# A change to a kernel

A Trainium2 kernel in raw Bass. Each change is traced through the code before it is run; then its result is given, and at the end why.

## The inputs

From the reference program:

~~~python
D_MODEL = 1024
BATCH = 1
SEQ = 512
DEPTH = 1
DEC_BATCH = 8
DEC_SEQ = 8
PAST_LEN = 2048
PAGE_SIZE = 128
CONV_DIM = 512
CONV_WIDTH = 31
N_HEADS = 8
QK_NOPE = 64
QK_ROPE = 32
QK_HEAD = QK_NOPE + QK_ROPE
V_HEAD = 64
Q_LORA = 384
KV_LORA = 256
ROPE_BASE = 10000.0
SCALE = QK_HEAD ** -0.5
Q_BLOCK = 128
D_FF = 2816
EPS = 1e-6
IN_SPLITS = (2 * CONV_DIM,
             2 * CONV_DIM + Q_LORA,
             2 * CONV_DIM + Q_LORA + KV_LORA,
             2 * CONV_DIM + Q_LORA + KV_LORA + QK_ROPE,
             2 * CONV_DIM + Q_LORA + KV_LORA + QK_ROPE + D_MODEL)
IN_COLS = 2 * CONV_DIM + Q_LORA + KV_LORA + QK_ROPE + 2 * D_MODEL
kernel_name = 'macaron_conv_mla_gated_hybrid_step'
~~~

The reference program's inputs, by name, type and shape:

~~~text
x_prompt: float32 [1, 512, 1024]
x_sample: float32 [8, 8, 1024]
cache_ckv: float32 [1, 160, 128, 256]
cache_kpe: float32 [1, 160, 128, 32]
state_conv: float32 [1, 8, 30, 512]
page_table: int32 [8, 16]
norm_ffn1: float32 [1, 1024]
ffn1_w_gu: float32 [1, 1024, 5632]
ffn1_w_down: float32 [1, 2816, 1024]
norm_mix: float32 [1, 1024]
w_in: float32 [1, 1024, 3744]
conv_w: float32 [1, 31, 512]
conv_b: float32 [1, 512]
conv_ln_g: float32 [1, 512]
conv_ln_b: float32 [1, 512]
w_conv_out: float32 [1, 512, 1024]
q_a_norm: float32 [1, 384]
w_uq: float32 [1, 384, 768]
kv_a_norm: float32 [1, 256]
w_uk: float32 [1, 256, 8, 64]
w_uv: float32 [1, 256, 8, 64]
q_head_norm: float32 [1, 96]
k_head_norm: float32 [1, 96]
w_attn_out: float32 [1, 512, 1024]
w_out: float32 [1, 1024, 1024]
norm_ffn2: float32 [1, 1024]
ffn2_w_gu: float32 [1, 1024, 5632]
ffn2_w_down: float32 [1, 2816, 1024]
~~~

## The kernel

This version passes the check below. Parts that the changes do not touch are left out, as marked.

~~~python
from contextlib import ExitStack
import numpy as np
import concourse.bass as bass
from concourse import mybir
F32 = mybir.dt.float32
F32R = mybir.dt.float32r
I32 = mybir.dt.int32
ALU = mybir.AluOpType
ACT = mybir.ActivationFunctionType
AX = mybir.AxisListType.X
ds = bass.ds
P = 128
D = 1024
KD = D // P
TP, NS, DS_ = 512, 8, 8
TS = NS * DS_
T = TP + TS
HALF = T // 2
PT_TILES = TP // P
NT = PT_TILES + 1
DFF = 2816
FT = DFF // P
DK = FT // 2
C = 512
CT = C // P
W = 31
PRE = W - 1
H, DN, DR, DV = 8, 64, 32, 64
DH = DN + DR
QL, KL = 384, 256
LAT = QL + KL + DR
LATC = -(-LAT // P)
PAST, PAGE = 2048, 128
NP = PAST // PAGE
SCALE = float(DH) ** -0.5
EPS = 1e-6
MASKED = -1e30
# ... lines 38 to 40 left out
HQ = H * DS_
HH = H // 2
KN, SQ = HH * DN, HH * DS_
KQ = KN + SQ
RAWS, HIS = 4, 2
G_FFN1, G_MIX, G_FFN2, G_CB, G_LG, G_LB, G_QA = 0, 8, 16, 24, 28, 32, 36
NG = G_QA + QL // P
CONVW = NG
NCOL = NG + CT * W
def constants():
    pos = np.concatenate([np.arange(TP), PAST + np.tile(np.arange(DS_), NS)]).astype(np.float32)
    inv = np.float32(10000.0) ** (-np.arange(0, DR, 2, dtype=np.float32) / np.float32(DR))
# ... lines 53 to 56 left out
    ident = np.eye(P, dtype=np.float32)
# ... lines 58 to 60 left out
    new = np.where((tok // DS_ == seq) & (tok % DS_ <= qq), 0.0, MASKED).astype(np.float32)
    return {"ident": ident, "causal": causal, "rope": rope, "new_mask": new}
def layer(nc, x_prompt, x_sample, cache_ckv, cache_kpe, state_conv, page_table, w, const, out):
    ctx = ExitStack()
    with ctx:
        lo_end = nc.sbuf_base
        cursor = [-(-lo_end // 64) * 64]
        def here(nbytes):
            at = cursor[0]
            cursor[0] += -(-nbytes // 32) * 32
            return at
        def place(name, shape, dt, at):
            return nc.alloc_sbuf_tensor_at(name, shape, dt, offset=at)
        def keep(name, shape, dt):
            return place(name, shape, dt, here(4 * int(np.prod(shape[1:]))))
        def sem(name):
            return ctx.enter_context(nc.semaphore(name))
# ... lines 78 to 83 left out
        ident = keep("ident", [P, P], F32)
# ... lines 85 to 101 left out
        XB = 4 * KD * T
# ... lines 103 to 114 left out
        S2 = S1 + 2 * XB + 4 * CT * T
        ext = place("ext", [P, CT, EXT], F32, S2)
        latT = place("latT", [P, LATC, T], F32, S2 + 4 * CT * EXT)
        lat = place("lat", [P, NT, LAT], F32, S2 + 4 * CT * EXT + 4 * LATC * T)
        LAT_AT = S2 + 4 * CT * EXT + 4 * LATC * T
        S3 = LAT_AT + 4 * NT * LAT
        w_uk = place("w_uk", [P, KL // P, H * DN], F32, S3)
        w_uv = place("w_uv", [P, KL // P, H * DV], F32, S3 + 4096)
# ... lines 123 to 126 left out
        w_uq = place("w_uq", [P, QL // P, H * DH], F32, W_AT)
        o_nat = place("o_nat", [P, NT, H * DV], F32, W_AT)
        assert W_AT + 4 * NT * H * DV <= nc.sbuf_usable_end, nc.sbuf_usable_end - W_AT
        q_nat = place("q_nat", [P, NT, H, DH], F32, A0)
        k_nat = place("k_nat", [P, NT, H, DH], F32, A0 + 15360)
        q_head = place("q_head", [P, PT_TILES, DH], F32, A0 + 30720)
        k_head = place("k_head", [P, PT_TILES, DH], F32, A0 + 32256)
        v_nat = place("v_nat", [P, PT_TILES, H * DV], F32, ring_at)
        qaT = [place(f"qaT{k}", [P, T], F32, at) for k, at in enumerate((tb_at, sumsq_at, S2 + 22656))]
        cT = place("cT", [P, KL // P, T], F32, S2 + 15104)
        c_new = place("c_new", [TS, KL], F32, kvg_at)
        head_ss = place("head_ss", [P, 2, NT, H], F32, S2 + 22048)
# ... lines 139 to 145 stand in the diff
        lat_ss = place("lat_ss", [P, 2, NT], F32, S2 + 26752)
        small = place("small", [P, 3, PT_TILES], F32, S2 + 26816)
        q_new = place("q_new", [TS, H, DH], F32, A0 + 16384)
        rope_rep = place("rope_rep", [TS, H, 4, DR], F32, A0 + 19456)
        qT_new = place("qT_new", [DN, H, TS], F32, A0 + 23552)
        kpeT_new = place("kpeT_new", [DR, TS], F32, A0 + 25600)
        w_ukT = place("w_ukT", [DN, H, KL], F32, S2 + 22656)
        q_pe = place("q_pe", [P, NS, 4, HQ], F32, ring_at)
        q_lat = place("q_lat", [P, KL // P, NS, H, DS_], F32, hi_at + 4 * DK * P)
        s_buf = place("s_buf", [P, 2, NP + 1, HQ], F32, S2 + 4 * CT * EXT)
        cT_hi = place("cT_hi", [P, 2, 2 * KL], F32R, S2 + 22656)
        cT_lo = place("cT_lo", [P, 2, 2 * KL], F32R, S2 + 26752)
        kq_hi = place("kq_hi", [P, KL // P, 2, SQ + KN + SQ], F32R, S2 + 30848)
        kq_lo = [place(f"kq_lo{k}", [P, 2, SQ + KN + SQ], F32R, at) for k, at in enumerate((S2 + 35968, ring_at + 8192))]
        o_all = [place(f"o_all{k}", [P, H, NS, DS_], F32, at) for k, at in enumerate((A0 + 33504, S2 + 38528))]
        assert S2 + 38528 + 4 * H * TS <= S3
        assert S2 + 35968 + 8 * (SQ + KN + SQ) <= S3 and 8192 + 8 * (SQ + KN + SQ) <= 2 * 4 * DK * P
        c_nat = place("c_nat", [P, 2, NP, KL], F32, A0)
# ... lines 164 to 167 left out
        kpe_nat = place("kpe_nat", [P, 2, NP, DR], F32, S3)
# ... lines 169 to 171 left out
        s_new = place("s_new", [TS, NS, H, DS_], F32, sumsq_at)
        o_lat = place("o_lat", [HQ, KL], F32, A0 + 35552)
# ... lines 174 to 176 left out
        ln_acc = place("ln_acc", [P, T], F32, S2)
        ln_stat = place("ln_stat", [P, T], F32, S2 + 4 * T)
        ln_tmp = place("ln_tmp", [P, 2, T], F32, S2 + 8 * T)
# ... lines 180 to 193 left out
        ps = ctx.enter_context(nc.psum_tensor("ps", [P, 8, 512], F32))
# ... lines 195 to 199 left out
        const_in = sem("const_in")
        x_in = sem("x_in")
        w_in_sem = [sem(f"w_arrived{r}") for r in range(RAWS)]
        w_hi_done, w_lo_done, w_used = sem("w_hi_done"), sem("w_lo_done"), sem("w_used")
        tr_done = sem("tr_done")
        unit_read = sem("unit_read")
        ones_done = sem("ones_done")
        x_done = sem("x_done")
        sq_done, acc_done = sem("sq_done"), sem("acc_done")
        xh_done, xl_done = sem("xh_done"), sem("xl_done")
        stat_done, var_done, inv_done, rstd_done = (sem(n) for n in ("stat_done", "var_done", "inv_done", "rstd_done"))
        silu_done, a_done, ah_done, al_done = (sem(n) for n in ("silu_done", "a_done", "ah_done", "al_done"))
        glu_sig, gate_sig = sem("glu_sig"), sem("gate_sig")
        conv_p_step, conv_s_step = sem("conv_p_step"), sem("conv_s_step")
        small_in, uq_in, late_in = sem("small_in"), sem("uq_in"), sem("late_in")
        filled = sem("filled")
        dve_step = sem("dve_step")
        act_step = sem("act_step")
        pool_step = sem("pool_step")
        ss_done, lat_inv, lat_root, lat_norm, kpe_done = (sem(n) for n in ("ss_done", "lat_inv", "lat_root", "lat_norm", "kpe_done"))
        q_roped, head_sq, head_red, q_gained, k_full, head_inv, head_root = (sem(n) for n in (
            "q_roped", "head_sq", "head_red", "q_gained", "k_full", "head_inv", "head_root"))
        ln_sum, ln_mean, ln_centred, ln_sq, ln_sumsq, ln_var, ln_eps, ln_inv, ln_root, ln_done = (sem(n) for n in (
            "ln_sum", "ln_mean", "ln_centred", "ln_sq", "ln_sumsq", "ln_var", "ln_eps", "ln_inv", "ln_root", "ln_done"))
        half_used, y_gated = sem("half_used"), sem("y_gated")
        masked, maxed, den_done = sem("masked"), sem("maxed"), sem("den_done")
# ... lines 226 to 232 stand in the diff
        q_hi_done, q_split = sem("q_hi_done"), sem("q_split")
        kpe_sq, kpe_red, kinv_done, kroot_done, new_copied, max_done, max_tr, diag_done, max_mm, shifted, p_done, p_summed, pages_used, lat_mm, lat_scaled, lat_tr, lat_read = (
            sem(n) for n in ("kpe_sq", "kpe_red", "kinv_done", "kroot_done", "new_copied", "max_done", "max_tr", "diag_done",
                             "max_mm", "shifted", "p_done", "p_summed", "pages_used", "lat_mm", "lat_scaled", "lat_tr", "lat_read"))
        soft_step = sem("soft_step")
        o_new_mm, oT_tr, oT_h, yh_done, yl_done, mh_done, ml_done, m_sum = (sem(n) for n in (
            "o_new_mm", "oT_tr", "oT_h", "yh_done", "yl_done", "mh_done", "ml_done", "m_sum"))
        new_stored = sem("new_stored")
        y_act, out_tr, out_read = sem("y_act"), sem("out_tr"), sem("out_read")
        rows_done = sem("rows_done")
        staged, head_tr, qT_done, kT_done, score_done, bias_done, exp_done, prob_tr, probT_done, pv_done, o_done = (sem(n) for n in (
            "staged", "head_tr", "qT_done", "kT_done", "score_done", "bias_done", "exp_done", "prob_tr", "probT_done", "pv_done", "o_done"))
        state_in, ext_done, stored = (sem(n) for n in ("state_in", "ext_done", "stored"))
# ... lines 246 to 278 left out
        def load_chunk(sp, n, r, src, k0, k1, col, width, wait=True):
# ... lines 280 to 282 left out
            dst = w_rawbuf[:, r, 0:(k1 - k0) * width].rearrange("p (k c) -> p k c", c=width)
# ... lines 284 to 292 left out
        def split_lo(pool, n, r, size):
            pool.wait_ge(w_hi_done, n + 1)
            for c in range(4):
                part = slice(c * size // 4, (c + 1) * size // 4)
                ins = pool.tensor_tensor(w_lobuf[:, r, part], w_rawbuf[:, r, part],
                                         w_hibuf[:, r % HIS, part].bitcast(F32), ALU.subtract)
            ins.then_inc(w_lo_done, 1)
        def product(pe, r, s, kts, hi, lo, width=P, w0=0, first=True, last=True, wait_k=None):
            for i, k in enumerate(kts):
# ... lines 302 to 306 left out
                for j, (a, b) in enumerate(((wh, hi), (wh, lo), (wl, hi))):
                    for h in range(2):
                        mm = pe.matmul(ps[0:width, 2 * s + h, 0:HALF], a, b[:, k, h * HALF:(h + 1) * HALF],
# ... lines 310 to 323 left out
        def at(s, t):
            return (s, t) if isinstance(s, int) else (None, t)
# ... lines 326 to 345 left out
        def _(sp):
# ... lines 347 to 356 left out
            def load_merge(i):
                n = n_merge + i
                sp.wait_ge(w_used, n - (RAWS - 1))
                dst = w_rawbuf[:, n % RAWS, 0:KD * P].rearrange("p (k c) -> p k c", c=P)
                src, t = wc if i < KD // 2 else wo, 2 * (i % (KD // 2))
# ... lines 362 to 385 left out
            sp.dma_start(w_uk[:, :, :], w["w_uk"][0].rearrange("(k p) h d -> p k (h d)", p=P)).then_inc(small_in, 16)
# ... lines 387 to 394 left out
            for s in range(NS):
                sp.dma_start(out["conv_s"][0, s, PRE - DS_:PRE, :], u_rows[s * DS_:(s + 1) * DS_, 1, :]).then_inc(stored, 16)
            sp.dma_start(out["conv_s"][0, :, 0:PRE - DS_, :], state_conv[0, :, DS_:PRE, :]).then_inc(stored, 16)
# ... lines 398 to 403 left out
            sp.dma_start(gk[:, :], w["k_head_norm"][0:1, :].broadcast_to([P, DH])).then_inc(late_in, 16)
            sp.dma_start(new_mask[:, :, :], const["new_mask"]).then_inc(late_in, 16)
            sp.wait_ge(kpe_done, 1)
            sp.wait_ge(lat_norm, NT)
            lc = lat[:, 0:PT_TILES, QL:QL + KL]
            sp.dma_start(out["ckv_p"][0, 0].rearrange("(i p) c -> p i c", p=P), lc).then_inc(stored, 16)
            sp.dma_start(out["kpe_p"][0, 0].rearrange("(i p) c -> p i c", p=P), lat[:, 0:PT_TILES, QL + KL:LAT]).then_inc(stored, 16)
            sp.dma_start(out["ckv_s"][0].rearrange("s t c -> (s t) c"), lat[0:TS, PT_TILES, QL:QL + KL]).then_inc(stored, 16)
            sp.dma_start(out["kpe_s"][0].rearrange("s t c -> (s t) c"), lat[0:TS, PT_TILES, QL + KL:LAT]).then_inc(stored, 16)
# ... lines 413 to 436 stand in the diff
                for b in range(2):
                    load_pages(i * 2 + b, b, i * 8 + 4 * (b - 2))
            sp.wait_ge(page_mm, NS * NP)
            for t in range(2, KD):
# ... lines 441 to 459 left out
        def _(pool):
# ... lines 461 to 480 left out
            def link(ins):
                steps[0] += 1
                ins.then_inc(pool_step, 1)
                pool.wait_ge(pool_step, steps[0])
            pool.wait_ge(unit_read, q_rows + NT)
            pool.memset(lat_ss[:, :, :], 1.0).then_inc(filled, 1)
            pool.memset(head_ss[:, :, :, :], 1.0).then_inc(filled, 1)
# ... lines 488 to 491 left out
            for i in range(NT):
# ... lines 493 to 495 left out
                pool.tensor_copy(k_nat[0:n, i, :, DN:DH], lat[0:n, i, None, QL + KL:LAT].broadcast_to([n, H, DR])).then_inc(k_full, 1)
            pool.wait_ge(k_full, NT)
            pool.wait_ge(late_in, 32)
            link(pool.tensor_tensor(gqk[:, :], gqk[:, :], gk[:, :], ALU.mult))
            for i in range(NT):
# ... lines 501 to 504 left out
                pool.tensor_tensor(q_nat[0:n, i], q_nat[0:n, i], gqk[0:n, None, :].broadcast_to([n, H, DH]), ALU.mult)\
                    .then_inc(q_gained, 1)
            pool.wait_ge(q_gained, NT)
            pool.wait_ge(pv_done, H)
            pool.memset(q_pe[:, :, :, :], 0.0).then_inc(filled, 1)
            pool.wait_ge(filled, 4)
            pool.wait_ge(ready_new, 1)
            pool.wait_ge(prep_mm, 2)
            pool.memset(s_buf[TS:P, :, NP, :], MASKED).then_inc(loop_free, 1)
# ... lines 514 to 520 stand in the diff
                pool.tensor_tensor(ta[:, 0:NP * DR], k, k, ALU.mult).then_inc(kpe_sq, 1)
            sequences(pool, squares)
            for t in range(1, KD):
                n = n_merge + t
                split_lo(pool, n, n % RAWS, KD * P)
# ... lines 526 to 532 left out
        def _(act):
# ... lines 534 to 538 left out
            act.dma_start(ident[:, :], const["ident"]).then_inc(const_in, 16)
            act.dma_start(causal[:, :], const["causal"]).then_inc(const_in, 16)
            act.dma_start(rope[:, :, :, :], const["rope"]).then_inc(const_in, 16)
            act.dma_start(kvg[:, :], w["kv_a_norm"][0:1, :].broadcast_to([P, KL])).then_inc(const_in, 16)
            act.dma_start(gqk[:, :], w["q_head_norm"][0:1, :].broadcast_to([P, DH])).then_inc(const_in, 16)
            def x_parts(v, t, c, gain, x_hi=x_hi):
                act.wait_ge(x_done, t + (KD * v + 1))
                if v or not isinstance(t, int) or t >= 2:
                    act.wait_ge(acc_done, t + (KD * v - 1))
                tile = xT[:, ds(t, 1), :]
                act.activation(sq[:, c % 2:c % 2 + 1, :], tile, ACT.Square).then_inc(sq_done, 1)
                act.activation(x_hi[:, ds(t, 1), :], tile, ACT.Copy, scale=cols[:, ds(t + gain, 1)]).then_inc(xh_done, 1)
# ... lines 551 to 619 left out
            def link(ins):
                steps[0] += 1
                ins.then_inc(act_step, 1)
                act.wait_ge(act_step, steps[0])
# ... lines 624 to 638 left out
            for i in range(NT):
                n = P if i < PT_TILES else TS
                for m, src in enumerate((q_nat, k_nat)):
# ... lines 642 to 646 left out
                    for b in range(2):
# ... lines 648 to 650 left out
                        act.activation(sq[0:n, b, 0:4 * DH].rearrange("p (h d) -> p h d", d=DH), src[0:n, i, 4 * b:4 * b + 4, :], ACT.Square)\
                            .then_inc(head_sq, 1)
            act.wait_ge(head_inv, 1)
            act.activation(head_ss[:, :, :, :], head_ss[:, :, :, :], ACT.Sqrt).then_inc(head_root, 1)
            def pT_copy(h):
                for g, (b0, b1, bank) in enumerate(GROUPS):
                    act.wait_ge(prob_tr, h * 3 + (g + 1))
                    if g == 0 and not (isinstance(h, int) and h == 0):
                        act.wait_ge(pv_done, h)
                    act.activation(probT[:, b0:b1, :], ps[:, bank, 0:(b1 - b0) * P].rearrange("p (b k) -> p b k", k=P), ACT.Copy)\
                        .then_inc(probT_done, 1)
# ... lines 662 to 668 left out
            def q_copy(h):
                act.wait_ge(head_tr, h + 1)
                if not (isinstance(h, int) and h == 0):
                    act.wait_ge(score_done, h * PT_TILES)
                act.activation(qT[:, :], ps[0:DH, 0, :], ACT.Copy).then_inc(qT_done, 1)
# ... lines 674 to 680 left out
                q_copy(h + 2)
                pT_copy(h)
                exps(h + 1)
            pT_copy(H - 2)
# ... lines 685 to 691 stand in the diff
            act.wait_ge(prep_lat, 1)
            queries_hi(0, 0)
            def pages_hi(n, b):
                act.wait_ge(ct_tr, n + 1)
                act.activation(cT_hi[:, b, :], ps[:, b, :], ACT.Copy).then_inc(ct_hi, 1)
            def soft_act(r, b):
                act.wait_ge(kinv_done, r + 1)
                act.activation(k_inv[:, :, :], k_inv[:, :, :], ACT.Sqrt).then_inc(kroot_done, 1)
                act.activation(s_buf[0:TS, b, NP, :], s_new[:, ds(r, 1), :, :].rearrange("p s h q -> p (s h q)"), ACT.Copy).then_inc(new_copied, 1)
# ... lines 701 to 705 left out
            def kpe_copy(s, g):
                act.wait_ge(pe_tr, s * 4 + (g + 1))
                if not (isinstance(s, int) and s == 0 and g < 2):
                    act.wait_ge(pe_scored, s * 4 + (g - 1))
                act.activation(kpeT[:, g % 2, :], ps[:, PEB, 4 * HQ:4 * HQ + P], ACT.Copy).then_inc(pe_copied, 1)
            def act_seq(s, b, uses, prev, nxt):
                soft = soft_act(s - 1, 1 - b) if prev else None
                for pp in range(NP // 2):
# ... lines 714 to 717 left out
                    for u in range(2):
# ... lines 719 to 721 left out
                        act.activation(s_buf[:, b, t, :].rearrange("p (g c) -> p g c", g=2), ps[:, n:n + 2, s_cols(b)], ACT.Copy).then_inc(scores_copied, 1)
                        for part in ln_parts(s, t):
                            act.activation(ln_stat[:, part * THIRD:(part + 1) * THIRD], ps[:, n + part % 2, KQ:KQ + THIRD], ACT.Copy, scale=1.0 / C)\
# ... lines 725 to 727 left out
                        act.activation(sq[:, u, 0:H * DN].rearrange("p (g c) -> p g c", g=2), ps[:, n:n + 2, k_cols(b)], ACT.Square).then_inc(page_sq, 1)
# ... lines 729 to 786 left out
        def _(pe):
            pe.wait_ge(const_in, 13 * 16)
            pe.transpose(ps[:, 7, 0:NG], gain_rows[:, :], ident[0:NG, 0:NG])
            for c in range(CT):
                tr = pe.transpose(ps[:, 7, NG + c * W:NG + (c + 1) * W], conv_rows[:, c * P:(c + 1) * P], ident[0:W, 0:W])
            tr.then_inc(tr_done, 1)
            pe.wait_ge(x_in, 80)
            for t in range(KD):
# ... lines 795 to 798 left out
                for i in range(NT):
                    n = P if i < PT_TILES else TS
                    c = (i % PT_TILES) * P
                    tr = pe.transpose(ps[:, 2 * (t % 4) + i // PT_TILES, c:c + n],
# ... lines 803 to 812 left out
            def sums(v):
                pe.wait_ge(acc_done, KD * (v + 1))
                pe.wait_ge(ones_done, 1)
                for b in range(3):
                    mm = pe.matmul(stat[:, b, :], ones[:, :], sumsq[:, b * (T // 3):(b + 1) * (T // 3)], start=True, stop=True)
# ... lines 818 to 851 left out
            rows = NS // 2 * PRE
            for b in range(2):
                for c in range(CT):
                    tr = pe.transpose(ps[:, 2 * s + b, c * rows:(c + 1) * rows],
# ... lines 856 to 866 left out
            for c in range(CT):
                pe.transpose(ps[0:PRE, 2 * s, c * P:(c + 1) * P], ext[:, c, TP:TP + PRE], ident[:, :])
                tr = pe.transpose(ps[0:TS, 2 * s + 1, c * P:(c + 1) * P], u_new[:, c, :], ident[:, :])
# ... lines 870 to 877 left out
            for i in range(NT):
# ... lines 879 to 882 left out
                for c in range(LATC):
                    k = min(P, LAT - c * P)
                    tr = pe.transpose(ps[0:n, 2 * s + c // 4, (c % 4) * P:(c % 4) * P + k], latT[0:k, c, i * P:i * P + n], ident[0:k, 0:k])
                tr.then_inc(tr_done, 1)
            four_gates(KD, q_gate2)
            for i in range(NT):
# ... lines 889 to 893 left out
                for c in range((QL + KL) // P):
                    tr = pe.transpose(ps[:, 2 * s + c // 4, (c % 4) * P:(c % 4) * P + n], lat[0:n, i, c * P:(c + 1) * P], ident[0:n, 0:n])
                tr.then_inc(tr_done, 1)
# ... lines 897 to 899 left out
            for i in range(NT):
# ... lines 901 to 904 left out
                for b in range(2):
                    for k in range(QL // P):
                        mm = pe.matmul(ps[0:n, 2 * s + b, 0:QL], qaT[k][:, i * P:i * P + n], w_uq[:, k, b * QL:(b + 1) * QL],
                                       start=k == 0, stop=k == QL // P - 1)
                mm.then_inc(rows_done, 1)
                s = (q + 1) % 4
                pe.wait_ge(unit_read, q - 2)
                for b, wt in enumerate((w_uk, w_uv)[0:1 if i == PT_TILES else 2]):
                    for k in range(KL // P):
                        mm = pe.matmul(ps[0:n, 2 * s + b, :], cT[:, k, i * P:i * P + n], wt[:, k, :], start=k == 0, stop=k == 1)
                mm.then_inc(rows_done, 1)
            def head_transposes(h):
                pe.wait_ge(staged, h + 1)
                if not (isinstance(h, int) and h < 3):
                    pe.wait_ge(o_done, h - 2)
                for i in range(PT_TILES):
                    pe.transpose(ps[0:DH, 0, i * P:(i + 1) * P], q_head[:, i, :], ident[:, :])
                    tr = pe.transpose(ps[0:DH, 1, i * P:(i + 1) * P], k_head[:, i, :], ident[:, :])
                tr.then_inc(head_tr, 1)
            def scores(h):
                pe.wait_ge(qT_done, h + 1)
                pe.wait_ge(kT_done, h + 1)
                if not (isinstance(h, int) and h == 0):
                    pe.wait_ge(exp_done, h * PT_TILES)
# ... lines 929 to 935 stand in the diff
                    if g == 2:
                        pe.wait_ge(probT_done, h * 3 + 1)
                    elif not (isinstance(h, int) and h == 0):
                        pe.wait_ge(probT_done, h * 3)
                    for b in range(b0, b1):
# ... lines 941 to 946 stand in the diff
                    pe.wait_ge(o_done, h)
                for g, (b0, b1, _) in enumerate(GROUPS):
                    pe.wait_ge(probT_done, h * 3 + (g + 1))
                    for b in range(b0, b1):
                        i, k = blocks[b]
                        mm = pe.matmul(ps[:, 0, i * DV:(i + 1) * DV], probT[:, b, :], v_nat[:, k, ds(h * DV, DV)], start=k == 0, stop=k == i)
                mm.then_inc(pv_done, 1)
# ... lines 954 to 957 left out
            scores(1)
            head_transposes(2)
            values(0)
            with pe.Fori(1, H - 2) as h:
# ... lines 962 to 999 stand in the diff
                    for k in range(2):
                        c = (2 * u + k) * P
                        tr = pe.transpose(ps[:, pp % 2, c:c + P], c_nat[:, b, 2 * pp + u, k * P:(k + 1) * P], ident[:, :])
                tr.then_inc(ct_tr, 1)
            def soft_pe(r, b):
                pe.wait_ge(const_in, 13 * 16)
                pe.wait_ge(max_done, r + 1)
                pe.transpose(ps[0:HQ, 7, 0:P], mx[:, :], ident[:, :]).then_inc(max_tr, 1)
# ... lines 1008 to 1012 left out
                for t in range(NP):
                    mm = pe.matmul(ps[0:HQ, 7, 0:KL], s_buf[:, b, t, :], c_nat[:, b, t, :], start=t == 0, stop=False)
                    if t % 4 == 3:
                        mm.then_inc(pages_used, 1)
                pe.matmul(ps[0:HQ, 7, 0:KL], s_buf[0:TS, b, NP, :], c_new[:, :], start=False, stop=False)
                pe.wait_ge(p_summed, r + 1)
                pe.matmul(ps[0:HQ, 7, KL:KL + 1], den_sum[:, :], ones[:, 0:1], start=False, stop=False)
                pe.matmul(ps[0:HQ, 7, KL:KL + 1], s_buf[0:TS, b, NP, :], ones[0:TS, 0:1], start=False, stop=True).then_inc(lat_mm, 1)
                yield
                pe.wait_ge(const_in, 13 * 16)
                pe.wait_ge(lat_scaled, r + 1)
                for k in range(2):
# ... lines 1025 to 1031 stand in the diff
                    .then_inc(pe_tr, 1)
            def kpe_scores(s, g):
                pe.wait_ge(pe_copied, s * 4 + (g + 1))
                pe.matmul(ps[:, PEB, 0:4 * HQ], kpeT[:, g % 2, :], q_pe[:, ds(s, 1), :, :].rearrange("p s j n -> p (s j n)"), start=True, stop=True)\
                    .then_inc(pe_scored, 1)
            def pe_seq(s, b, uses, prev, nxt):
                soft = soft_pe(s - 1, 1 - b) if prev else None
                for pp in range(NP // 2):
                    g = pp // 2
                    if pp + 1 < NP // 2:
                        transpose_pair(s, b, uses, pp + 1)
                    elif nxt:
# ... lines 1044 to 1049 stand in the diff
                            pe.wait_ge(ct_lo, s * (NP // 2) + (pp + 1))
                        if t == 0:
                            pe.wait_ge(q_split, s + 1)
                        if not (isinstance(s, int) and s == 0 and t < 2):
                            pe.wait_ge(page_sq, s * NP + (t - 1))
# ... lines 1055 to 1059 left out
                        for k in range(2):
                            c = (2 * u + k) * P
                            hi, lo = cT_hi[:, pp % 2, c:c + P], cT_lo[:, pp % 2, c:c + P]
                            for j, (a, m) in enumerate(((hi, kq_hi[:, k]), (hi, kq_lo[k]), (lo, kq_hi[:, k]))):
                                for half in range(2):
                                    mm = pe.matmul(ps[:, page_banks(t) + half, 0:KQ], a, m[:, half, cols],
# ... lines 1066 to 1076 stand in the diff
                n = n_merge + i0 + t // 2
                pe.wait_ge(w_lo_done, n + 1)
                product(pe, n % RAWS, s, range(CT), hi, lo, w0=(t % 2) * CT, wait_k=wait_k).then_inc(w_used if t % 2 else half_used, 1)
            def y_product(t):
                if t >= 3:
# ... lines 1082 to 1099 left out
            for h in range(H):
                for k in range(2):
                    mm = pe.matmul(ps[0:TS, 6, h * DV:(h + 1) * DV], o_all[k][:, h].rearrange("p s q -> p (s q)"), w_uv[:, k, h * DV:(h + 1) * DV],
                                   start=k == 0, stop=k == 1)
            mm.then_inc(o_new_mm, 1)
# ... lines 1105 to 1107 left out
            for c in range(CT):
                s = (q_o + c) % 4
                pe.wait_ge(y_gated, min(KD, KD - 2 + c))
                for i in range(NT):
                    n = P if i < PT_TILES else TS
                    c0 = (i % PT_TILES) * P
                    tr = pe.transpose(ps[:, 2 * s + i // PT_TILES, c0:c0 + n], o_nat[0:n, i, c * P:(c + 1) * P], ident[0:n, 0:n])
# ... lines 1115 to 1125 left out
            for t in range(KD):
                if t >= 4:
                    pe.wait_ge(out_read, t - 3)
                for i in range(NT):
                    n = P if i < PT_TILES else TS
                    c = (i % PT_TILES) * P
                    tr = pe.transpose(ps[0:n, 2 * (t % 4) + i // PT_TILES, c:c + P], xT[:, t, i * P:i * P + n], ident[:, :])
                tr.then_inc(out_tr, 1)
        @block.vector
        def _(dve):
# ... lines 1136 to 1195 left out
            rows = NS // 2 * PRE
            for c in range(CT):
                for b in range(2):
                    cp = dve.tensor_copy(hist[:, c, b * NS // 2:(b + 1) * NS // 2, 0:PRE],
                                         ps[:, 2 * s + b, c * rows:(c + 1) * rows].rearrange("p (s t) -> p s t", t=PRE))
            cp.then_inc(unit_read, 1)
            def tap(ct, k, done):
                src = ext[:, ds(ct, 1), ds(k, TP)]
                dst = y[:, ds(ct, 1), 0:TP]
# ... lines 1205 to 1246 left out
            for c in range(LATC):
                rows = min(P, LAT - c * P)
# ... lines 1249 to 1268 left out
            def link(ins):
                steps[0] += 1
                ins.then_inc(dve_step, 1)
                dve.wait_ge(dve_step, steps[0])
# ... lines 1273 to 1341 left out
            def stage(h):
                for m, (dst, src) in enumerate(((q_head, q_nat), (k_head, k_nat))):
                    inv = head_ss[:, m, 0:PT_TILES, ds(h, 1)].broadcast_to([P, PT_TILES, DH])
                    ins = dve.tensor_tensor(dst[:, :, :], src[:, 0:PT_TILES, ds(h, 1), :].rearrange("p i h d -> p i (h d)"), inv, ALU.mult)
# ... lines 1346 to 1351 left out
            def maxima(h):
                for i in range(PT_TILES):
                    dve.wait_ge(score_done, h * PT_TILES + (i + 1))
                    blk = ps[:, 2 + i, i * P:(i + 1) * P]
                    dve.tensor_tensor(blk, blk, causal[:, :], ALU.add).then_inc(masked, 1)
# ... lines 1357 to 1360 left out
                dve.tensor_scalar(small[:, 1, :], small[:, 0, :], -SCALE, None, ALU.mult).then_inc(bias_done, 1)
            def inverse_sums(h):
                dve.wait_ge(exp_done, h * PT_TILES + PT_TILES)
                if not (isinstance(h, int) and h == 0):
                    dve.wait_ge(o_done, h)
                dve.reciprocal(den_inv[:, :], small[:, 2, :]).then_inc(den_done, 1)
            def outputs(h):
                dve.wait_ge(pv_done, h + 1)
                dve.wait_ge(den_done, h + 1)
                dst = o_nat[:, 0:PT_TILES, ds(h * DV, DV)]
                src = ps[:, 0, 0:PT_TILES * DV].rearrange("p (i d) -> p i d", d=DV)
                dve.tensor_tensor(dst, src, den_inv[:, :, None].broadcast_to([P, PT_TILES, DV]), ALU.mult).then_inc(o_done, 1)
# ... lines 1373 to 1386 left out
            stage(3)
            outputs(0)
            with dve.Fori(1, H - 3) as h:
                step(h)
# ... lines 1391 to 1423 stand in the diff
                for k in range(2):
                    q = q_lat[:, k, ds(s, 1), :, :].rearrange("p s (g h) q -> p g (s h q)", g=2)
                    ins = dve.tensor_tensor(kq_lo[k][:, :, q_cols_of(b)], q, kq_hi[:, k, :, q_cols_of(b)].bitcast(F32), ALU.subtract)
# ... lines 1427 to 1437 stand in the diff
            SOFT = 5
            def soft_dve(r, b):
                def own(ins, k):
                    ins.then_inc(soft_step, 1)
                    dve.wait_ge(soft_step, r * SOFT + k)
                dve.wait_ge(kpe_sq, r + 1)
                dve.tensor_reduce(kpe_ss[:, :], ta[:, 0:NP * DR].rearrange("p (t d) -> p t d", d=DR), AX, ALU.add).then_inc(kpe_red, 1)
                dve.wait_ge(kpe_red, r + 1)
                dve.wait_ge(page_red, (r + 1) * NP)
                own(dve.tensor_tensor(k_inv[:, :, :], page_ss[:, :, :], kpe_ss[:, :, None].broadcast_to([P, NP, H]), ALU.add), 1)
                own(dve.tensor_scalar(k_inv[:, :, :], k_inv[:, :, :], 1.0 / DH, EPS, ALU.mult, ALU.add), 2)
# ... lines 1449 to 1452 left out
                sv = s_buf[:, b, 0:NP, :].rearrange("p t (h q) -> p (t h) q", q=DS_)
                own(dve.tensor_tensor(sv, sv, k_inv[:, :, :].rearrange("p t h -> p (t h)")[:, :, None].broadcast_to([P, NP * H, DS_]), ALU.mult), 3)
# ... lines 1455 to 1459 left out
                dve.tensor_scalar(diag[:, :], ident[0:HQ, 0:HQ], top[:, :], None, ALU.mult).then_inc(diag_done, 1)
# ... lines 1461 to 1463 left out
                dve.tensor_tensor(s_buf[:, b, 0:NP, :], s_buf[:, b, 0:NP, :], m.broadcast_to([P, NP, HQ]), ALU.subtract)
# ... lines 1465 to 1467 left out
                dve.tensor_reduce(den_sum[:, :], s_buf[:, b, 0:NP, :].rearrange("p t n -> p n t"), AX, ALU.add).then_inc(p_summed, 1)
# ... lines 1469 to 1471 left out
                dve.tensor_scalar(o_lat[:, :], ps[0:HQ, 7, 0:KL], inv_den[:, :], None, ALU.mult).then_inc(lat_scaled, 1)
                yield
                dve.wait_ge(lat_tr, r + 1)
                for k in range(2):
                    ins = dve.tensor_copy(o_all[k][:, :, ds(r, 1), :].rearrange("p h s q -> p h (s q)"),
# ... lines 1477 to 1479 left out
            def channel_sum(c):
# ... lines 1481 to 1485 left out
                dve.tensor_tensor(ln_acc[:, :], y[:, 0, :] if c == 1 else ln_acc[:, :], y[:, c, :], ALU.add).then_inc(ln_sum, 1)
# ... lines 1487 to 1491 left out
            def square_sum(c):
# ... lines 1493 to 1495 left out
                else:
                    dve.wait_ge(ln_sumsq, c)
                    dve.tensor_tensor(ln_acc[:, :], ln_acc[:, :], ln_tmp[:, c % 2, :], ALU.add).then_inc(ln_sumsq, 1)
            def ln_inverse(h):
                part = ln_stat[:, h * HALF:(h + 1) * HALF]
                dve.wait_ge(ln_var, 3)
                dve.tensor_scalar(part, part, EPS, None, ALU.add).then_inc(ln_eps, 1)
                dve.wait_ge(ln_eps, h + 1)
                dve.reciprocal(part, part).then_inc(ln_inv, 1)
            def ln_scale(c):
                dve.wait_ge(ln_root, 1)
                dve.tensor_tensor(y[:, c, :], y[:, c, :], ln_stat[:, :], ALU.mult).then_inc(ln_done, 1)
# ... lines 1508 to 1510 left out
            def late_tap(k):
                tap(CT - 1, k, k + AT_LOOP if not isinstance(k, int) or k else None)
            def dve_seq(s, b, uses, prev, nxt):
                soft = soft_dve(s - 1, 1 - b) if prev else None
                if prev:
                    next(soft)
                for pp in range(NP // 2):
                    if pp + 1 < NP // 2 or nxt:
                        pages_lo(s * (NP // 2) + (pp + 1), (pp + 1) % 2)
# ... lines 1520 to 1525 stand in the diff
                        late_tap(s * PER + (EARLY - PER + (0, 1, 2, 4, 5, 6).index(pp)))
                    if at(s, pp)[0] == NS - 3:
                        if pp < 2:
                            channel_sum(pp + 1)
# ... lines 1530 to 1535 left out
                    if at(s, pp)[0] == NS - 2:
# ... lines 1537 to 1542 left out
                    for u in range(2):
                        t = 2 * pp + u
                        dve.wait_ge(page_sq, s * NP + (t + 1))
                        dve.tensor_reduce(page_ss[:, t, :], sq[:, u, 0:H * DN].rearrange("p (h d) -> p h d", d=DN), AX, ALU.add).then_inc(page_red, 1)
                    if pp % 2:
                        g = pp // 2
                        dve.wait_ge(pe_scored, s * 4 + (g + 1))
                        dve.wait_ge(scores_copied, s * NP + 4 * (g + 1))
                        sv = s_buf[:, b, 4 * g:4 * g + 4, :]
                        dve.tensor_tensor(sv, ps[:, PEB, 0:4 * HQ].rearrange("p (t n) -> p t n", t=4), sv, ALU.add).then_inc(scores_read, 1)
# ... lines 1553 to 1558 stand in the diff
            def y_gate(t):
                product_done(t, 0)
                dve.tensor_tensor(halves(gates[:, t, :]), unit(y_unit(t)), halves(gates[:, t, :]), ALU.mult).then_inc(y_gated, 1)
            tail = soft_dve(NS - 1, 1)
            for c in range(CT):
# ... lines 1564 to 1581 left out
            for c in range(CT):
                s = (q_o + c) % 4
                dve.wait_ge(oT_h, c + 1)
                dve.tensor_tensor(oT_lo[:, c, 0:TP], ps[:, 2 * s, :], oT_hi[:, c, 0:TP].bitcast(F32), ALU.subtract)
                dve.tensor_tensor(oT_lo[:, c, TP:T], ps[:, 2 * s + 1, 0:TS], oT_hi[:, c, TP:T].bitcast(F32), ALU.subtract).then_inc(unit_read, 1)
            for t in range(KD):
# ... lines 1588 to 1591 left out
                dve.tensor_tensor(halves(tb[:, :]), unit(q % 4), halves(gates[:, KD + t, :]), ALU.mult).then_inc(unit_read, 1)
# ... lines 1593 to 1629 left out
~~~

## The check

Each version is built for the chip and then run in the instruction-level simulator with its race detector on. The run must end, and the outputs must be finite and agree with the reference within bounds. A version can fail by a data race, a semaphore race, a deadlock, NaN or inf, wrong values, a read of memory that it has not written, or a refusal by the build. The simulator fills memory that was never written with NaN and refuses most reads of bytes that still belong to an earlier tile. The race detector takes semaphore waits and drains, with what follows from them, as order. Queue order serves between TensorE's matmuls and transposes, except in the row-tile case below; on another engine it does not order a compute instruction's write after an earlier compute instruction's read, whatever the distance. It also counts as data races, when nothing orders them, two engines on one PSUM bank and 32-partition quadrant, reads included; two matmuls from different row tiles of one tiling mode into one bank and quadrant; and two Pool instructions in which different Q7 cores both read or both write the same 16 partitions, the cores being counted from each operand's start partition. A wait on an engine's compute instruction covers its earlier compute instructions. Most reads of SBUF or PSUM bytes last written under another tensor's name are refused, padding included.

## Change 1, to the kernel above

~~~diff
--- before.py
+++ after.py
@@ -139,7 +139,7 @@
         new_mask = place("new_mask", [TS, NS, DS_], F32, S2 + 22400)
         qT = place("qT", [DH, TP], F32, S2 + 22656)
         kT = place("kT", [DH, TP], F32, S2 + 24704)
-        den_inv = place("den_inv", [P, PT_TILES], F32, S2 + 27264)
+        den_inv = place("den_inv", [P, PT_TILES], F32, S2 + 22368)
         gk = place("gk", [P, DH], F32, S2 + 26880)
         prob = place("prob", [P, PT_TILES, TP], F32, LAT_AT)
         probT = place("probT", [P, 10, P], F32, LAT_AT + 8192)
@@ -226,7 +226,8 @@
         prep_q, prep_tr, prep_copied, prep_mm, prep_lat, ready_new, uk_split, loop_free = (sem(n) for n in (
             "prep_q", "prep_tr", "prep_copied", "prep_mm", "prep_lat", "ready_new", "uk_split", "loop_free"))
         ukT_done, pages_in = sem("ukT_done"), sem("pages_in")
-        page_in = [[sem(f"page_in{b}{g}") for g in range(NP // 4)] for b in range(2)]
+        ckv_in = [[sem(f"ckv_in{b}{g}") for g in range(NP // 4)] for b in range(2)]
+        kpe_in = [[sem(f"kpe_in{b}{g}") for g in range(NP // 4)] for b in range(2)]
         ct_tr, ct_hi, ct_lo = sem("ct_tr"), sem("ct_hi"), sem("ct_lo")
         page_mm, page_sq, page_red = (sem(n) for n in ("page_mm", "page_sq", "page_red"))
         pe_tr, pe_copied, pe_scored, scores_copied, scores_read = (sem(n) for n in ("pe_tr", "pe_copied", "pe_scored", "scores_copied", "scores_read"))
@@ -413,24 +414,23 @@
             sp.wait_ge(rows_done, 2 * NT)
             sp.dma_start(pages[:, :], page_table.rearrange("(a s) p -> a (s p)", a=1)).then_inc(pages_in, 16)
             sp.wait_ge(pages_in, 16)
-            def load_page(src, dst, s, b, t):
+            def load_page(src, dst, landed, s, b, t):
                 page = sp.value_load(pages[0:1, ds(s * NP + t, 1)], min_val=0, max_val=cache_ckv.shape[1] - 1)
-                sp.dma_start(dst[:, b, t, :], src[0, ds(page, 1), :, :].rearrange("a p c -> (a p) c")).then_inc(page_in[b][t // 4], 16)
+                sp.dma_start(dst[:, b, t, :], src[0, ds(page, 1), :, :].rearrange("a p c -> (a p) c")).then_inc(landed[b][t // 4], 16)
             def load_pages(s, b, used=None):
                 for g in range(NP // 4):
                     if used is not None:
                         sp.wait_ge(pages_used, used + (g + 1))
                     for t in range(4 * g, 4 * g + 4):
-                        load_page(cache_ckv, c_nat, s, b, t)
-                        load_page(cache_kpe, kpe_nat, s, b, t)
-            sp.wait_ge(o_done, H)
+                        load_page(cache_ckv, c_nat, ckv_in, s, b, t)
+                        load_page(cache_kpe, kpe_nat, kpe_in, s, b, t)
             sp.wait_ge(prep_q, 1)
             for t in range(NP):
-                load_page(cache_ckv, c_nat, 0, 0, t)
-            sp.wait_ge(prep_tr, 3)
+                load_page(cache_ckv, c_nat, ckv_in, 0, 0, t)
+            sp.wait_ge(prep_tr, 2)
             sp.wait_ge(uk_split, 1)
             for t in range(NP):
-                load_page(cache_kpe, kpe_nat, 0, 0, t)
+                load_page(cache_kpe, kpe_nat, kpe_in, 0, 0, t)
             sp.wait_ge(prep_mm, 2)
             load_pages(1, 1)
             with sp.Fori(1, NS // 2) as i:
@@ -514,7 +514,7 @@
             pool.wait_ge(loop_free, 1)
             def squares(s, b, uses, prev, nxt):
                 for g in range(NP // 4):
-                    pool.wait_ge(page_in[b][g], uses * 128)
+                    pool.wait_ge(kpe_in[b][g], uses * 64)
                 if prev:
                     pool.wait_ge(kpe_red, s)
                 k = kpe_nat[:, b].rearrange("p t d -> p (t d)")
@@ -685,7 +685,9 @@
             exps(H - 1)
             pT_copy(H - 1)
             act.wait_ge(prep_tr, 2)
-            act.activation(w_ukT[:, :, :].rearrange("p h c -> p (h c)"), ps[0:DN, 4:8, :].rearrange("p b n -> p (b n)"), ACT.Copy).then_inc(ukT_done, 1)
+            act.wait_ge(den_done, H)
+            act.activation(w_ukT[:, :, :].rearrange("p h c -> p (h c)"), ps[0:DN, 2:6, :].rearrange("p b n -> p (b n)"), ACT.Copy).then_inc(ukT_done, 1)
+            act.wait_ge(pv_done, H)
             act.activation(kq_hi[:, :, :, SQ:KQ], w_uk[:, :, :].rearrange("p k (g c) -> p k g c", g=2), ACT.Copy).then_inc(q_hi_done, 1)
             def queries_hi(s, b):
                 act.activation(kq_hi[:, :, :, q_cols_of(b)], queries(s).rearrange("p k (g c) -> p k g c", g=2), ACT.Copy).then_inc(q_hi_done, 1)
@@ -929,7 +931,7 @@
                 for i in range(PT_TILES):
                     pe.matmul(ps[:, 2 + i, 0:(i + 1) * P], qT[:, i * P:(i + 1) * P], kT[:, 0:(i + 1) * P], start=True, stop=True)\
                         .then_inc(score_done, 1)
-            def values(h, ahead=True):
+            def values(h, ahead=True, between=None):
                 blocks = [(i, k) for i in range(PT_TILES) for k in range(i + 1)]
                 for g, (b0, b1, bank) in enumerate(GROUPS):
                     pe.wait_ge(exp_done, h * PT_TILES + (blocks[b1 - 1][0] + 1))
@@ -941,6 +943,8 @@
                         i, k = blocks[b]
                         tr = pe.transpose(ps[:, bank, (b - b0) * P:(b - b0 + 1) * P], prob[:, i, k * P:(k + 1) * P], ident[:, :])
                     tr.then_inc(prob_tr, 1)
+                if between:
+                    between()
                 if ahead:
                     pe.wait_ge(qT_done, h + 3)
                 elif isinstance(h, int):
@@ -962,38 +966,40 @@
                 scores(h + 1)
                 head_transposes(h + 2)
                 values(h)
+            def key_weights():
+                for h in range(H):
+                    for k in range(2):
+                        c = h * KL + k * P
+                        tr = pe.transpose(ps[0:DN, 2 + c // 512, c % 512:c % 512 + P], w_uk[:, k, h * DN:(h + 1) * DN], ident[:, :])
+                tr.then_inc(prep_tr, 1)
             scores(H - 1)
-            values(H - 2, ahead=False)
-            values(H - 1, ahead=False)
-            pe.wait_ge(o_done, H)
             pe.wait_ge(prep_q, 1)
             for h in range(H):
-                pe.transpose(ps[0:DN, 0, h * TS:(h + 1) * TS], q_new[:, h, 0:DN], ident[0:TS, 0:TS])
-                tr = pe.transpose(ps[:, 1, h * TS:(h + 1) * TS], rope_rep[:, h, :, :].rearrange("p r d -> p (r d)"), ident[0:TS, 0:TS])
+                tr = pe.transpose(ps[0:DN, 1, h * TS:(h + 1) * TS], q_new[:, h, 0:DN], ident[0:TS, 0:TS])
             tr.then_inc(prep_tr, 1)
-            pe.wait_ge(probT_done, 3 * H)
+            values(H - 2, ahead=False)
+            values(H - 1, ahead=False, between=key_weights)
             for h in range(H):
-                for k in range(2):
-                    c = h * KL + k * P
-                    tr = pe.transpose(ps[0:DN, 4 + c // 512, c % 512:c % 512 + P], w_uk[:, k, h * DN:(h + 1) * DN], ident[:, :])
+                tr = pe.transpose(ps[:, 7, h * TS:(h + 1) * TS], rope_rep[:, h, :, :].rearrange("p r d -> p (r d)"), ident[0:TS, 0:TS])
             tr.then_inc(prep_tr, 1)
-            pe.transpose(ps[0:DR, 2, 0:TS], k_nat[0:TS, PT_TILES, 0, DN:DH], ident[0:TS, 0:TS]).then_inc(prep_tr, 1)
+            pe.transpose(ps[0:DR, 6, 0:TS], k_nat[0:TS, PT_TILES, 0, DN:DH], ident[0:TS, 0:TS]).then_inc(prep_tr, 1)
             pe.wait_ge(prep_copied, 1)
             pe.wait_ge(ukT_done, 1)
             for k in range(2):
                 for h in range(H):
-                    mm = pe.matmul(ps[:, 3 * k, h * TS:(h + 1) * TS], w_ukT[:, h, k * P:(k + 1) * P], qT_new[:, h, :], start=True, stop=True)
+                    mm = pe.matmul(ps[:, 2 + 2 * k, h * TS:(h + 1) * TS], w_ukT[:, h, k * P:(k + 1) * P], qT_new[:, h, :], start=True, stop=True)
             mm.then_inc(prep_mm, 1)
-            pe.wait_ge(prep_copied, 3)
-            pe.wait_ge(prep_lat, 1)
-            for k in range(2):
-                pe.matmul(ps[0:TS, 1, :], cT[:, k, TP:T], q_lat[:, k].rearrange("p s h q -> p (s h q)"), start=k == 0, stop=False)
-            pe.matmul(ps[0:TS, 1, :], kpeT_new[:, :], q_pe[0:DR, :, 0, :], start=False, stop=True)\
-                .then_inc(prep_mm, 1)
+            def new_scores():
+                pe.wait_ge(prep_copied, 3)
+                pe.wait_ge(prep_lat, 1)
+                for k in range(2):
+                    pe.matmul(ps[0:TS, 7, :], cT[:, k, TP:T], q_lat[:, k].rearrange("p s h q -> p (s h q)"), start=k == 0, stop=False)
+                pe.matmul(ps[0:TS, 7, :], kpeT_new[:, :], q_pe[0:DR, :, 0, :], start=False, stop=True)\
+                    .then_inc(prep_mm, 1)
             def transpose_pair(s, b, uses, pp):
                 n = s * (NP // 2) + pp
                 if pp % 2 == 0:
-                    pe.wait_ge(page_in[b][pp // 2], uses * 128)
+                    pe.wait_ge(ckv_in[b][pp // 2], uses * 64)
                 if not (isinstance(s, int) and s == 0 and pp < 2):
                     pe.wait_ge(ct_lo, n - 1)
                 for u in range(2):
@@ -1025,7 +1031,8 @@
                     tr = pe.transpose(ps[:, 7, k * HQ:(k + 1) * HQ], o_lat[:, k * P:(k + 1) * P], ident[0:HQ, 0:HQ])
                 tr.then_inc(lat_tr, 1)
                 yield
-            def kpe_transpose(s, b, g):
+            def kpe_transpose(s, b, g, uses):
+                pe.wait_ge(kpe_in[b][g], uses * 64)
                 if not (isinstance(s, int) and s == 0 and g == 0):
                     pe.wait_ge(scores_read, s * 4 + g)
                 pe.transpose(ps[:, PEB, 4 * HQ:4 * HQ + P], kpe_nat[:, b, 4 * g:4 * g + 4, :].rearrange("p t d -> p (t d)"), ident[:, :])\
@@ -1044,6 +1051,8 @@
                         transpose_pair(s + 1, 1 - b, uses + b, 0)
                     if prev and pp in (2, 3, 5, 7):
                         next(soft)
+                    if at(s, pp) == (0, 2):
+                        new_scores()
                     for u in range(2):
                         t = 2 * pp + u
                         if u == 0:
@@ -1066,11 +1075,10 @@
                                                    start=k == 0 and j == 0, stop=k == 1 and j == 2)
                         mm.then_inc(page_mm, 1)
                         if t % 4 == 0:
-                            kpe_transpose(s, b, g)
+                            kpe_transpose(s, b, g, uses)
                         elif t % 4 == 2:
                             kpe_scores(s, g)
-            pe.wait_ge(ready_new, 1)
-            pe.wait_ge(loop_free, 1)
+            pe.wait_ge(o_done, H)
             transpose_pair(0, 0, 1, 0)
             sequences(pe, pe_seq)
             def merge_half(t, s, i0, hi, lo, wait_k=None):
@@ -1391,33 +1399,33 @@
                 stage(h + 3)
                 outputs(h)
             step(H - 3)
+            inv = head_ss[0:TS, 0, PT_TILES, :, None].broadcast_to([TS, H, DH])
+            link(dve.tensor_tensor(q_new[:, :, :], q_nat[0:TS, PT_TILES], inv, ALU.mult))
+            dve.tensor_copy(rope_rep[:, :, :, :], q_new[:, :, None, DN:DH].broadcast_to([TS, H, 4, DR])).then_inc(prep_q, 1)
             outputs(H - 3)
             inverse_sums(H - 2)
             maxima(H - 1)
             outputs(H - 2)
+            dve.wait_ge(prep_tr, 1)
+            dve.tensor_copy(qT_new[:, :, :].rearrange("p h t -> p (h t)"), ps[0:DN, 1, :]).then_inc(prep_copied, 1)
             inverse_sums(H - 1)
             outputs(H - 1)
-            inv = head_ss[0:TS, 0, PT_TILES, :, None].broadcast_to([TS, H, DH])
-            link(dve.tensor_tensor(q_new[:, :, :], q_nat[0:TS, PT_TILES], inv, ALU.mult))
-            dve.tensor_copy(rope_rep[:, :, :, :], q_new[:, :, None, DN:DH].broadcast_to([TS, H, 4, DR])).then_inc(prep_q, 1)
-            dve.wait_ge(prep_tr, 1)
-            dve.tensor_copy(qT_new[:, :, :].rearrange("p h t -> p (h t)"), ps[0:DN, 0, :]).then_inc(prep_copied, 1)
-            dve.wait_ge(filled, 4)
-            for j in range(4):
+            def rope_queries(j):
                 rows = slice(j * DR, (j + 1) * DR)
-                cp = dve.tensor_copy(q_pe[rows, :, j, :].rearrange("p s (h q) -> p h s q", q=DS_),
-                                     ps[rows, 1, :].rearrange("p (h s q) -> p h s q", h=H, s=NS))
-            cp.then_inc(prep_copied, 1)
-            dve.wait_ge(prep_tr, 3)
-            dve.tensor_copy(kpeT_new[:, :], ps[0:DR, 2, 0:TS]).then_inc(prep_copied, 1)
+                return dve.tensor_copy(q_pe[rows, :, j, :].rearrange("p s (h q) -> p h s q", q=DS_),
+                                       ps[rows, 7, :].rearrange("p (h s q) -> p h s q", h=H, s=NS))
             dve.wait_ge(q_hi_done, 1)
             for k in range(2):
                 uk = w_uk[:, k].rearrange("p (g c) -> p g c", g=2)
                 ins = dve.tensor_tensor(kq_lo[k][:, :, SQ:KQ], uk, kq_hi[:, k, :, SQ:KQ].bitcast(F32), ALU.subtract)
             ins.then_inc(uk_split, 1)
+            dve.wait_ge(prep_tr, 3)
+            dve.wait_ge(filled, 4)
+            for j in range(2):
+                rope_queries(j)
             dve.wait_ge(prep_mm, 1)
             for k in range(2):
-                ins = dve.tensor_copy(q_lat[:, k].rearrange("p s h q -> p h s q"), ps[:, 3 * k, :].rearrange("p (h s q) -> p h s q", h=H, s=NS))
+                ins = dve.tensor_copy(q_lat[:, k].rearrange("p s h q -> p h s q"), ps[:, 2 + 2 * k, :].rearrange("p (h s q) -> p h s q", h=H, s=NS))
             ins.then_inc(prep_lat, 1)
             def queries_lo(s, b):
                 dve.wait_ge(q_hi_done, s + 2)
@@ -1427,11 +1435,12 @@
                 ins.then_inc(q_split, 1)
             dve.wait_ge(prep_lat, 1)
             queries_lo(0, 0)
-            dve.wait_ge(prep_mm, 2)
-            new = s_new[:, :, :, :]
-            link(dve.tensor_tensor(new, ps[0:TS, 1, :].rearrange("p (s h q) -> p s h q", h=H, q=DS_),
-                                   head_ss[0:TS, 1, PT_TILES, None, :, None].broadcast_to([TS, NS, H, DS_]), ALU.mult))
-            dve.tensor_tensor(new, new, new_mask[:, :, None, :].broadcast_to([TS, NS, H, DS_]), ALU.add).then_inc(ready_new, 1)
+            def new_scores():
+                dve.wait_ge(prep_mm, 2)
+                new = s_new[:, :, :, :]
+                link(dve.tensor_tensor(new, ps[0:TS, 7, :].rearrange("p (s h q) -> p s h q", h=H, q=DS_),
+                                       head_ss[0:TS, 1, PT_TILES, None, :, None].broadcast_to([TS, NS, H, DS_]), ALU.mult))
+                dve.tensor_tensor(new, new, new_mask[:, :, None, :].broadcast_to([TS, NS, H, DS_]), ALU.add).then_inc(ready_new, 1)
             def pages_lo(n, b):
                 dve.wait_ge(ct_hi, n + 1)
                 dve.tensor_tensor(cT_lo[:, b, :], ps[:, b, :], cT_hi[:, b, :].bitcast(F32), ALU.subtract).then_inc(ct_lo, 1)
@@ -1520,6 +1529,10 @@
                     if pp == 4 and nxt:
                         queries_lo(s + 1, 1 - b)
                     if isinstance(s, int) and s == 0:
+                        if pp == 3:
+                            new_scores()
+                        if pp == 7:
+                            dve.wait_ge(loop_free, 1)
                         if pp < EARLY:
                             late_tap(pp)
                     elif not isinstance(s, int) and pp in (0, 1, 2, 4, 5, 6):
@@ -1553,6 +1566,11 @@
                     if prev and pp in (0, 1, 2, 3, 5, 7):
                         next(soft)
             pages_lo(0, 0)
+            for j in range(2, 4):
+                cp = rope_queries(j)
+            cp.then_inc(prep_copied, 1)
+            dve.wait_ge(prep_tr, 4)
+            dve.tensor_copy(kpeT_new[:, :], ps[0:DR, 6, 0:TS]).then_inc(prep_copied, 1)
             sequences(dve, dve_seq)
             def product_done(t, i0):
                 dve.wait_ge(w_used if t % 2 else half_used, (n_merge if t % 2 else 0) + i0 + t // 2 + 1)
~~~

### Trace

1. The diff, hunk by hunk.
 - `den_inv` moves from S2+27264 to S2+22368.
 - `page_in` becomes `ckv_in` and `kpe_in`, and the thresholds go from `uses * 128` to `uses * 64`.
 - SP drops `sp.wait_ge(o_done, H)`; its kpe loads now wait for `prep_tr` 2 instead of 3.
 - Pool `squares` waits on `kpe_in`.
 - ACT copies `w_ukT` from banks 2:6 after `den_done` H, and `kq_hi` after `pv_done` H.
 - PE `values` gains `between`. `key_weights` writes banks 2–5, the q_new transposes go to bank 1, rope to bank 7, and the new kpe to bank 6. The prep matmuls go to banks 2 and 4. `new_scores` goes to bank 7, inside sequence 0 at pp 2. `kpe_transpose` waits `kpe_in`. The PE waits on `ready_new` and `loop_free` go.
 - DVE moves q_new/rope_rep and the qT_new copy earlier, and splits the rope copies around `pages_lo(0, 0)`. It copies kpeT_new from bank 6 after that, runs `new_scores` at pp 3, and waits on `loop_free` at pp 7.

2. Does the moved `den_inv` touch a neighbour? `head_ss` is 2·5·8·4 = 320 bytes from 22048, ending at 22368. `den_inv` takes 16 bytes to 22384, and `new_mask` starts at 22400. It fits. The old place lay inside `w_ukT` (22656..30848) and `cT_lo`.

3. Semaphores per page group: four ckv loads of 16 give 64 per use, and kpe the same. PE waits `ckv_in` in `transpose_pair` and `kpe_in` in `kpe_transpose`; Pool waits `kpe_in` for all four groups. Each wait asks for the full sum of its group, as the Trainium skill's DMA page requires, so the counts agree.

4. Is q_new written too early? It covers A0+16384..19456 and rope_rep reaches 23552, over k_nat tiles 0–3, which `stage(7)` reads on DVE. Queue order does not order that write after the read. The body of `step` is left out, but `maxima(H-1)` needs kT for head 7, so a kT copy waiting on `head_tr` 8 (behind `staged` 8) falls in or before `step(H-3)` if DVE makes it. No fault is visible in the printed lines. k_nat tile 4 (27648..30720) stays untouched for its transpose.

5. SP loads c_nat b=0 (A0..A0+16384) after `prep_q`. q_nat's last reads are `stage(7)` and the linked q_new product, both earlier on DVE than the incrementing rope_rep copy. This closes. kpe b=0 covers w_uk's first half; `prep_tr` 2 follows `key_weights`, and `uk_split` follows the ACT and DVE reads. c_nat b=1 waits `prep_mm` 2, after PE's reads of q_new, rope_rep, qT_new and kpeT_new.

6. Deadlock? PE: scores(7), wait `prep_q`, q transposes, values(6). DVE: q_new and `prep_q` before `outputs(5)`, which needs pv_done 6, already issued before scores(7). `outputs(6)` needs values(6), and only then does DVE wait `prep_tr` 1, already issued. ACT's `den_done` 8 comes from `inverse_sums(7)`, which needs only exps(7). In sequence 0, `prep_mm` 2 comes at pp 2, `ready_new` at pp 3, the Pool memset next, and DVE's wait at pp 7. There is no cycle.

7. Is `key_weights` safe in banks 2–5? In values(7) the g=2 wait is exp_done 7·4+4 = 32, so ACT has read all four score banks, and DVE's maxima precede those exps. c runs to 1920, so the last bank is 5. `w_ukT` overlaps qT, kT, `small` and part of `prob`; `prep_tr` 2 follows PE's reads of these, and `den_done` 8 covers DVE's read of `small`. `kq_hi` over probT waits `pv_done` 8. These close.

8. Does the late `new_scores` still find its operands? The size assertion needs EXT of at least 832; 542+304 = 846 fits, putting `s_buf` at S2+13536. cT columns TP:T for k=0 are 17152..17408, under `s_buf` slots 14–15 of b=0. Those are copied at pp 7, after `page_mm` increments that follow PE's pp-2 read. The k=1 part lies in b=1, used from sequence 1. The head_ss entries read sit at 22336..22368, beyond `s_buf`'s end at 22240.

9. q_pe rows j=2,3 are now written after `pages_lo(0, 0)`. `kpe_scores(0, 0)` runs at t=2, behind the pp=1 wait `ct_lo` ≥ 2. That second increment comes from `pages_lo(1, 1)` in `dve_seq`, later on DVE than the rope copies. This is ordered.

10. Who touches bank 6 while DVE reads it? DVE's order is `pages_lo(0, 0)` (ct_lo = 1), rope copies 2 and 3 from bank 7, wait `prep_tr` 4, then `dve.tensor_copy(kpeT_new[:, :], ps[0:DR, 6, 0:TS])`, giving `prep_copied` 3. PE does not wait for `prep_copied` 3 until `new_scores` at (0, 2), t=4.

11. Which bank is PEB? Its definition is left out. In the loop the c transposes use banks 0 and 1 (`pp % 2`) and the soft path bank 7. The page products use two banks each, double buffered (`page_sq` waited as t−1, skipped for t<2), so four banks. Banks 2–6 are left: four for the products and one for PEB. Bank 6 is therefore either PEB (first written by PE at t=0) or a product bank (written at t=0 or 1). PEB = 7 would instead meet the soft and new-score traffic there.

12. What must PE wait for before pp 0's writes? `ct_lo` ≥ 1, `q_split` ≥ 1 (both earlier on DVE than the kpeT_new copy), `kpe_in[0][0]` ≥ 64 (behind `prep_tr` 2 and `uk_split`, also earlier), and nothing else printed. `scores_read` is skipped at s=0, g=0. So `pe.transpose(ps[:, PEB, 4 * HQ:4 * HQ + P], ...)` on all 128 partitions can run while DVE reads partitions 0–31 of that bank. Could disjoint columns (256.. against 0..64) save it? No: the Trainium skill's PSUM page states that a different address in the same bank and quadrant still collides. `kpe_copy` on ACT waits only for `pe_tr`, so its read of PEB can meet the DVE read too. The old code ordered this through `ready_new`, which PE waited for before any page work; that wait is gone. Lines 1055–1059 are left out and could hold a wait, but the printed ones close nothing.

13. Bank 7 for comparison: rope copies 2 and 3 read it, and PE's next write is in `new_scores` after `prep_copied` 3. DVE reads the result after `prep_mm` 2. Bank 1 is reused at pp 1 only after `prep_copied` 1, bank 0 after `o_done` 8, and banks 2 and 4 after `q_split`. Only bank 6 is left open.

14. Weighing: memory overlaps, counts and liveness hold on the printed lines. Bank 6 has a DVE read, moved behind the `ct_lo` increment that releases PE, and a PE write into the same bank and quadrant with no wait between them. The detector judges by ordering, so it would report this on any schedule. The forecast is a data race on the PSUM bank, tempered by the unprinted PEB value and the five hidden lines.

Verdict before the run: it fails with a data race (chance of passing: 17 in 100).

### Result

The version failed with a data race.

~~~text
PsumBankConflict: PSUM bank conflict (core 0): PE WRITE(ps) and the earlier DVE READ(ps) both use PSUM bank 6, partitions 0-31, and nothing orders them: the earlier instruction is DVE instruction #556 and engine PE is only synchronized with DVE instructions through #553.
Prior Instruction I-12433 : DVE TensorCopy wait:S[prep_tr]>=4 out=[dt.float32@kpeT_new_108_set:[[64, 32], [1, 64]]] in=[dt.float32@ps_set+3072:[[4096, 32], [1, 64]]]  update:S[prep_copied]++1
Current Instruction I-7716 :  PE Matmult wait:S[kpe_in00]>=64 out=[dt.float32@ps_set+3328:[[4096, 128], [1, 128]]] in=[dt.float32@ident_53_set:[[128, 128], [1, 128]], dt.float32@kpe_nat_125_set:[[1024, 128], [1, 128]]] start_tensor_calc=True stop_tensor_calc=True is_transpose=True tile_size=(128, 128) tile_position=(0, 0)  update:S[pe_tr]++1
~~~

## Trying a fix

Step 12 found this. DVE #556 is the `kpeT_new` copy from bank 6, after the `ct_lo` increment; PE, synchronized only through #553, writes `PEB`, now shown as bank 6. The first `kpe_transpose` must wait for `prep_copied` 3; waiting there leaves the moved DVE work in place.

~~~diff
--- before.py
+++ after.py
@@ -1036,4 +1036,6 @@
                 if not (isinstance(s, int) and s == 0 and g == 0):
                     pe.wait_ge(scores_read, s * 4 + g)
+                else:
+                    pe.wait_ge(prep_copied, 3)
                 pe.transpose(ps[:, PEB, 4 * HQ:4 * HQ + P], kpe_nat[:, b, 4 * g:4 * g + 4, :].rearrange("p t d -> p (t d)"), ident[:, :])\
                     .then_inc(pe_tr, 1)
~~~

The third `prep_copied` increment is on the bank 6 read itself, so PE's write and ACT's later `kpe_copy` follow it. DVE reaches that copy needing only pair 0 and the preparatory transposes, all issued earlier on PE, so no cycle appears. Banks 2 and 4 stay behind `q_split`, bank 7 behind the same count. The remaining risk is a second fault that this one hid, perhaps in left-out lines or in an overlap of memory. Chance of passing: 85 in 100.

The patched version passed the check.

The run confirms that `pe.wait_ge(prep_copied, 3)` orders the reported pair; the patched version was not run on a chip. The patch cures the fault. It gives up the overlap of the first `kpe_transpose` and later PE work with DVE's rope copies 2 and 3 and its `kpeT_new` copy. The forecast's "needing only pair 0 and the preparatory transposes" is false: DVE also waits for the `prep_mm` 1 matmuls and `filled` 4 from Pool.

## Why change 1 failed

The deciding rule is the check's and the Trainium skill's PSUM page's: two engines on one bank and quadrant collide even at different columns. Before the change, `pe.wait_ge(prep_copied, 3)` and `pe.wait_ge(ready_new, 1)` both stood ahead of the page work and held PE back until DVE had made its `kpeT_new` copy. The change moved the first into `new_scores` at pp 2 and removed the second. A chip would be harmed whenever the two overlap in time, with a collision error and probably wrong data in DVE's read; not run.

The trace in hindsight. Three details are false, and none changes the verdict. Step 4 puts q_new and rope_rep over k_nat tiles 0–3; a tile is 3072 bytes and tile 3 starts at A0+24576, so up to 23552 they cover tiles 0–2. Step 6 says `inverse_sums(7)` needs only exps(7); it also waits `o_done` 7, which `outputs(6)` raises earlier on DVE. Step 12 says nothing else is printed before pp 0's writes; `pe.wait_ge(o_done, H)` and the `ckv_in[0][0]` wait are, and both are met by events that do not depend on the `kpeT_new` copy. Step 12 still decided the case. Step 11 rested on the left-out PEB value and argued for 6 or a product bank; the message settles it as 6. It also settles step 12's doubt about the five hidden lines: no wait in them orders this pair. Step 4 rested on the left-out body of `step`; the patched version passed, so nothing there was a fault. Step 12's second clash, `kpe_copy` on ACT against the same read, was not reported. In the patched version it is closed too, since the first PE transpose, whose `pe_tr` increment releases ACT, waits for the `kpeT_new` copy.

To carry over. When a change removes or postpones a wait that held one engine back, or moves a PSUM access on another engine later, find the last instruction the remaining waits cover and check every PSUM access after it, by bank and quadrant rather than by column.
